# A change to a kernel

A Trainium2 kernel in raw Bass. Each change is traced through the code before it is run; then its result is given, and at the end why.

## The inputs

From the reference program:

~~~python
D_MODEL = 1024
BATCH = 1
SEQ = 512
DEPTH = 1
N_Q_HEADS = 16
N_KV_HEADS = 4
HEAD_DIM = 64
WINDOW = 128
ATTN_BLOCK = WINDOW
SSD_EXPAND = 2
D_INNER = SSD_EXPAND * D_MODEL
SSD_HEAD_DIM = 64
N_SSD_HEADS = D_INNER // SSD_HEAD_DIM
N_SSD_GROUPS = 4
D_STATE = 128
SSD_CONV = 4
CHUNK = 128
D_FF = 2816
FFN_CONV = 3
EPS = 1e-5
NEG = -1e30
Q_DIM = N_Q_HEADS * HEAD_DIM
KV_DIM = N_KV_HEADS * HEAD_DIM
BC_DIM = N_SSD_GROUPS * D_STATE
XBC_DIM = D_INNER + 2 * BC_DIM
IN_SPLITS = (Q_DIM, KV_DIM, KV_DIM, D_INNER, XBC_DIM, N_SSD_HEADS, D_MODEL, D_MODEL)
IN_DIM = sum(IN_SPLITS)
kernel_name = "hybrid_swa_sink_ssd_convffn"
_drawn_inputs = setup_inputs
def setup_inputs(seed: int = 0) -> dict:
    key = jax.random.key(seed)
    ks = jax.random.split(key, 24)
    f32 = jnp.float32
    nrm = lambda k, shape, scale: jax.random.normal(k, shape, f32) * scale
    dt0 = jnp.exp(jax.random.uniform(ks[9], (DEPTH, N_SSD_HEADS), f32,
                                     jnp.log(0.001), jnp.log(0.1)))
    return {
        "x": nrm(ks[0], (BATCH, SEQ, D_MODEL), 1.0),
        "norm1_w": 1.0 + nrm(ks[1], (DEPTH, D_MODEL), 0.02),
        "w_in": nrm(ks[2], (DEPTH, D_MODEL, IN_DIM), D_MODEL ** -0.5),
        "b_gate": nrm(ks[3], (DEPTH, 2 * D_MODEL), 0.02),
        "attn_sinks": nrm(ks[4], (DEPTH, N_Q_HEADS), 0.5),
        "w_attn_o": nrm(ks[5], (DEPTH, Q_DIM, D_MODEL), Q_DIM ** -0.5),
        "ssd_conv_w": nrm(ks[6], (DEPTH, SSD_CONV, XBC_DIM), SSD_CONV ** -0.5),
        "ssd_conv_b": nrm(ks[7], (DEPTH, XBC_DIM), 0.02),
        "dt_bias": dt0 + jnp.log(-jnp.expm1(-dt0)),
        "a_log": jnp.log(jax.random.uniform(ks[10], (DEPTH, N_SSD_HEADS), f32, 1.0, 16.0)),
        "d_skip": 1.0 + nrm(ks[11], (DEPTH, N_SSD_HEADS), 0.02),
        "ssd_norm_w": 1.0 + nrm(ks[12], (DEPTH, D_INNER), 0.02),
        "w_ssd_o": nrm(ks[13], (DEPTH, D_INNER, D_MODEL), D_INNER ** -0.5),
        "w_out": nrm(ks[14], (DEPTH, D_MODEL, D_MODEL), D_MODEL ** -0.5),
        "norm2_w": 1.0 + nrm(ks[15], (DEPTH, D_MODEL), 0.02),
        "w_up": nrm(ks[16], (DEPTH, D_MODEL, 2 * D_FF), D_MODEL ** -0.5),
        "ffn_conv_w": nrm(ks[17], (DEPTH, FFN_CONV, 2 * D_FF), FFN_CONV ** -0.5),
        "ffn_conv_b": nrm(ks[18], (DEPTH, 2 * D_FF), 0.02),
        "w_down": nrm(ks[19], (DEPTH, D_FF, D_MODEL), D_FF ** -0.5),
        "final_norm_w": 1.0 + nrm(ks[20], (D_MODEL,), 0.02),
    }
def setup_inputs(seed=0):
    import zlib
    import numpy as np
    out = dict(_drawn_inputs(seed))
    spreads = {}
    factors = {'norm1_w': 3.161,
     'b_gate': 8.0,
     'attn_sinks': 28.496,
     'ssd_conv_b': 3.838,
     'd_skip': 62.704,
     'ssd_norm_w': 5.556,
     'norm2_w': 4.27,
     'ffn_conv_b': 4.311,
     'final_norm_w': 8.709}
    for name, (base, spread) in spreads.items():
        noise = np.random.default_rng([zlib.crc32(name.encode()), seed]).standard_normal(out[name].shape)
        drawn = base * np.exp(spread * noise) if base else spread * noise
        out[name] = __import__('jax').numpy.asarray(drawn.astype(out[name].dtype))
    for name, factor in factors.items():
        out[name] = (out[name] * factor).astype(out[name].dtype)
    return out
~~~

## The kernel

This version passes the check below. Parts that the changes do not touch are left out, as marked.

~~~python
import concourse.bass as bass
from concourse import mybir
from contextlib import ExitStack
F32 = mybir.dt.float32
F32R = mybir.dt.float32r
I32 = mybir.dt.int32
ALU = mybir.AluOpType
ACT = mybir.ActivationFunctionType
AX = mybir.AxisListType
P = 128
SEQ, D = 512, 1024
NT = SEQ // P
KT = D // P
HQ, HKV, HD = 16, 4, 64
GQ = HQ // HKV
DI = 2 * D
NH, NG, NS = 32, 4, 128
HG = NH // NG
TG = DI // NG // P
XBC = DI + 2 * NG * NS
FF = 2816
FT = FF // P
EPS = 1e-5
NEG = -1e30
Q0 = 0
K0 = Q0 + HQ * HD
V0 = K0 + HKV * HD
Z0 = V0 + HKV * HD
X0 = Z0 + DI
B0 = X0 + DI
DT0 = X0 + XBC
GA0 = DT0 + NH
GS0 = GA0 + D
CH = 2048
VW = HKV * HD + NH
CHUNKS = [("vd", 0), ("vd", 1), ("k", 0)] + [("q", i) for i in range(4)]
CHUNKS += [("bc", i) for i in range(4)]
CHUNKS += [("xs", 0), ("xs", 1), ("z", 0), ("z", 1), ("xs", 2), ("xs", 3), ("z", 2), ("z", 3)]
for _i in range(4):
    CHUNKS += [("ga", _i), ("ao", _i)]
CHUNKS += [("xs", 4), ("xs", 5), ("z", 4), ("z", 5), ("xs", 6), ("xs", 7), ("z", 6), ("z", 7)]
CHUNKS += [("gs", i) for i in range(4)]
CHUNKS += [("so", fk) for fk in ((0, 0), (1, 0), (2, 0), (0, 1), (1, 1), (3, 0), (2, 1), (3, 1))]
SO_BANK = (0, 2, 4, 0)
CHUNKS += [("out", i) for i in range(4)]
CHUNKS += [("up", i) for i in range(22)]
CHUNKS += [("down", i) for i in range(12)]
AT = {ch: n for n, ch in enumerate(CHUNKS)}
UP0 = AT[("up", 0)]
UP_LOOP = (1, FT // 2 - 1)
def is_loop(kind, i):
    return kind == "up" and UP_LOOP[0] <= i // 2 < UP_LOOP[1]
def opens_loop(kind, i):
    return kind == "up" and i == 2 * UP_LOOP[0]
FORM_B = ("vd", "out", "down")
DONE = {}
_n = 0
for _c, (_kind, _i) in enumerate(CHUNKS):
    for _p in range(4 if _kind in FORM_B else 2):
        _n += 1
        DONE[_c, _p] = _n
    DONE[_c] = _n
_c2, _c3 = AT[("out", 2)], AT[("out", 3)]
for _p in range(4):
    DONE[_c2, _p], DONE[_c3, _p] = DONE[_c2 - 1] + 2 * _p + 1, DONE[_c2 - 1] + 2 * _p + 2
DONE[_c2] = DONE[_c2, 3]
N_ATT = NT * HKV
N_SSD = NG * NT
SLOTS = {"PE": 2, "ACT": 3, "DVE": 3, "POOL": 1}
ATT_STAGES = (
    ("PE", "scores", 1), ("PE", "probs_t", 5), ("PE", "values", 7), ("ACT", "own_scores", 1),
    ("ACT", "exponentials", 4), ("ACT", "probs_t_out", 7), ("ACT", "attended_hi", 10),
    ("DVE", "mask_and_max", 1), ("DVE", "probabilities", 4), ("DVE", "probs_t_own", 7),
    ("DVE", "attended_lo", 10), ("POOL", "probs_t_prev", 2))
SSD_STAGES = (
    ("PE", "x_and_bc", 1), ("PE", "products", 4), ("ACT", "load_decay", -7),
    ("ACT", "load_start_decay", 4), ("ACT", "bc_out", 1), ("ACT", "start_decay", 5),
    ("ACT", "squares", 7), ("ACT", "clamp_0", -3), ("ACT", "clamp_1", -2), ("ACT", "decay", -1), ("DVE", "x_dt", 2),
    ("DVE", "decayed_cb", 3), ("DVE", "new_state", 5), ("DVE", "gated_y", 5), ("POOL", "mask_cb", 0),
    ("POOL", "x_skip_term", 1), ("POOL", "sum_tiles", 1))
RIDES = {}
def ride(engine, slot, what, n):
    RIDES.setdefault((engine, slot), []).append((n, what))
def first_unit(n):
    if n < N_SSD // 2:
        return 2 * AT[("ga", 0)] + 2.125 * n
    return 2 * AT[("xs", 6)] - 1 + 1.875 * (n - N_SSD // 2)
for _n in range(N_ATT):
    for _e, _w, _v in ATT_STAGES:
        ride(_e, int((2 * AT[("bc", 0)] - 4.5 + 1.5 * _n) * SLOTS[_e]) + _v, _w, _n)
for _n in range(N_SSD):
    for _e, _w, _v in SSD_STAGES:
        ride(_e, int(first_unit(_n) * SLOTS[_e]) + _v, _w, _n)
for _g in range(NG):
    _n = _g * NT + NT - 1
    _u = int(first_unit(_n)) + 4
    _last = _g == NG - 1
    _u += 0 if _last else 1
    ride("PE", 2 * _u - 1, "sum_features", _n)
    ride("PE", 2 * _u + (3 if _last else 5), "spread_rms", _n)
    for _k in range(TG + 2):
        _at = _u + (min(_k, 1) if _last else _k + (_k > 0))
        ride("ACT", 3 * _at + 2, "group_norm", (_g, _k))
        ride("DVE", 3 * _at + (4 if not _last and _k == 0 else 2), "group_norm", (_g, _k))
_u = 2 * AT[("q", 1)] + 1
ride("PE", 2 * _u + 1, "cumulated_decay", -2)
ride("PE", 2 * _u + 5, "cumulated_decay", -1)
ride("ACT", 3 * _u + 2, "cumulated_decay", -2)
ride("DVE", 3 * _u + 8, "cumulated_decay", -1)
ride("ACT", 3 * _u + 11, "end_decays", -1)
ride("DVE", 3 * _u + 14, "end_decays", -1)
def rides_at(engine, c, u, slot=0):
    return sorted(RIDES.get((engine, SLOTS[engine] * (2 * c + u) + slot), []),
                  key=lambda r: r[0] if isinstance(r[0], int) else r[0][0] * NT + NT - 1.5)
def att_step(n):
    return 2 * (n // 8) + n % 2, (n % 8) // 2
def hybrid_layer(nc, x, norm1_w, w_in, b_gate, attn_sinks, w_attn_o, ssd_conv_w, ssd_conv_b, dt_bias,
                 a_log, d_skip, ssd_norm_w, w_ssd_o, w_out, norm2_w, w_up, ffn_conv_w, ffn_conv_b,
                 w_down, final_norm_w, out):
    ctx = ExitStack()
    with ctx:
        base = 16512
        def sb(name, shape, kb, dt=F32):
            return nc.alloc_sbuf_tensor_at(name, shape, dt, offset=base + int(kb * 1024))
        xn_hi = sb("xn_hi", [P, KT, SEQ], 0, F32R)
        xn_lo = sb("xn_lo", [P, KT, SEQ], 16, F32R)
        raw = sb("w_raw", [P, 2, CH], 32)
        whi = sb("w_hi", [P, 2, CH], 48, F32R)
        wlo = sb("w_lo", [P, 2, CH], 64, F32R)
        xs = sb("xs", [P, 16, SEQ], 80)
        y_hi = sb("y_hi", [P, 16, SEQ], 80, F32R)
        sz = sb("sz", [P, 16, SEQ], 112)
        y_lo = sb("y_lo", [P, 16, SEQ], 112, F32R)
        bc = sb("bc", [P, 2 * NG, SEQ], 144)
        qT = sb("qT", [P, 8, SEQ], 160)
        a_hi = sb("a_hi", [P, 8, SEQ], 160, F32R)
        a_lo = sb("a_lo", [P, 8, SEQ], 96, F32R)
        kT = sb("kT", [P, 2, SEQ], 176)
        v = sb("v", [P, NT, HKV * HD], 180)
        cacc = sb("conv_acc", [P, 2, SEQ], 184)
        cth = sb("conv_tanh", [P, 2, SEQ], 188)
        xnat = sb("x_nat", [P, NT, D], 112)
        xsc = sb("x_scaled", [P, 2, D], 128)
        junk = sb("junk", [P, D], 136)
        stage = sb("param_rows", [P, 3, P], 140)
        dskb = sb("d_skip_rows", [P, NH], 141.5)
        n1row = sb("norm1_row", [P, D], 144)
        sp = [sb(f"softplus{i}", [P, NT * NH], 112 + 0.5 * i) for i in range(6)]
        acsT = sb("acs_t", [NH, SEQ], 116)
        S = sb("scores", [P, 2, GQ, P], 128)
        Pr = sb("probs", [P, 2, GQ, P], 132)
        pt = sb("probs_t", [P, GQ, P], 136)
        ptc = sb("probs_t_cur", [P, 2, GQ, P], 138)
        ptp_of = [sb(f"probs_t_prev{i}", [P, GQ, P], o) for i, o in enumerate((142, 203.5))]
        ag_of = [sb(f"decay{i}", [P, 3, HG, P], o) for i, o in enumerate((128, 160))]
        xc_of = [sb(f"xdt{i}", [P, SEQ], o) for i, o in enumerate((140, 172))]
        xcd_of = [sb(f"xdt_decayed{i}", [P, SEQ], o) for i, o in enumerate((142, 174))]
        e2 = sb("decay_off", [P, TG, P], 176)
        st = sb("state", [P, SEQ], 178)
        yo = sb("y_off", [P, SEQ], 180)
        bncb = sb("b_nat_cb", [P, 2 * P], 182)
        sq2 = sb("y_sq_sums", [P, NT, P], 203.5)
        sq1 = sb("y_sq_pair", [P, 2 * P], 205.5)
        mix_hi = sb("mix_hi", [P, KT, SEQ], 144, F32R)
        mix_lo = sb("mix_lo", [P, KT, SEQ], 160, F32R)
        h = sb("h", [P, NT, D], 0)
        hn_hi = sb("hn_hi", [P, KT, SEQ], 16, F32R)
        hn_lo = sb("hn_lo", [P, KT, SEQ], 80, F32R)
        hsc = sb("h_scaled", [P, 2, D], 100)
        n2row = sb("norm2_row", [P, D], 108)
        hjunk = sb("h_junk", [P, D], 96)
        act_hi = sb("act_hi", [P, FT, SEQ], 96, F32R)
        act_lo = sb("act_lo", [P, FT, SEQ], 140, F32R)
        ga2 = sb("gated", [P, 2, SEQ], 203.5)
        fnw = sb("final_norm_row", [P, D], 16)
        fo = sb("final_out", [P, NT, D], 80)
        fjunk = sb("f_junk", [P, 512], 28)
        ident = sb("ident", [P, P], 192)
        ones = sb("ones", [P, P], 192.5)
        tri = sb("tri", [P, P], 193)
        mprevT = sb("mask_prev_t", [P, P], 194)
        mprev = sb("mask_prev", [P, P], 194.5, I32)
        negt = sb("neg_tile", [P, P], 195)
        pcol = sb("param_cols", [P, 3, P], 195.5)
        small = sb("small", [P, 512], 197)
        dt = sb("dt", [P, NT, NH], 199)
        nacs = sb("neg_acs", [P, NT, NH], 199.5)
        cdec = sb("chunk_decay", [P, NT, NH], 193.5)
        dsk = sb("d_cols", [P, 16], 200.25)
        dtr = sb("dt_raw", [P, NT, NH], 200.5)
        nA = sb("neg_a", [P, NH], 201)
        dtb = sb("dt_bias", [P, NH], 201.25)
        cwh = sb("half_conv", [P, P], 201.5)
        fwh = sb("half_ffn", [P, 4, FT], 202)
        bgh = sb("half_gate_bias", [P, 16], 202.5)
        PS = ctx.enter_context(nc.psum_tensor("banks", [P, 8, 512], F32))
        NX = XBC // P
        PARAM_SIZES = (5 * NX, 4 * FT + 32, 4 * FT)
        CW = lambda k, t: cwh[:, k * NX + t:k * NX + t + 1]
        CB = lambda t: cwh[:, 4 * NX + t:4 * NX + t + 1]
        bg0 = 4 * FT
        snw = pcol[:, 1, bg0 + 16:bg0 + 32]
        def FW(k, j, f):
            if j:
                return fwh[:, k, bass.ds(f, 1)]
            return pcol[:, 1 + k // 2, bass.ds((k % 2) * 2 * FT + f, 1)]
        ss, sd, rs = small[:, 0:8], small[:, 8:16], small[:, 16:24]
        mx, m_, nm, rsum, es, den, rden = [small[:, 104 + 8 * k:112 + 8 * k].rearrange("p (b j) -> p b j", b=2)
                                           for k in range(7)]
        snk = small[:, 52:68]
        epsc = small[:, 68:69]
        ddt = small[:, 320:320 + NT * NH].rearrange("p (t h) -> p t h", t=NT)
        fss, fsd, frs = small[:, 80:84], small[:, 84:88], small[:, 88:92]
        gsd, grs = small[:, 172:176], small[:, 176:180]
        fhs, fhb = small[:, 160:164], small[:, 164:168]
        acs = small[:, 192:192 + NT * NH]
        hss, hsd, hrs = small[:, 92:96], small[:, 96:100], small[:, 100:104]
        acs_d = nc.dram_tensor("acs_scratch", [NH, SEQ], F32, kind="Internal").ap()
        mixa_d = nc.dram_tensor("mixa_scratch", [KT, P, SEQ], F32, kind="Internal").ap()
        gs_d = nc.dram_tensor("gs_scratch", [KT, P, SEQ], F32, kind="Internal").ap()
        PARAM_ROWS = [
            (stage[0:96, 0, :], ssd_conv_w[0].rearrange("k (t p) -> (k t) p", p=P)),
            (stage[96:120, 0, :], ssd_conv_b[0].rearrange("(t p) -> t p", p=P)),
            (stage[0:88, 1, :], ffn_conv_w[0, 0:2].rearrange("k (t p) -> (k t) p", p=P)),
            (stage[88:104, 1, :], b_gate[0].rearrange("(t p) -> t p", p=P)),
            (stage[104:120, 1, :], ssd_norm_w[0].rearrange("(t p) -> t p", p=P)),
            (stage[0:44, 2, :], ffn_conv_w[0, 2].rearrange("(t p) -> t p", p=P)),
            (stage[44:88, 2, :], ffn_conv_b[0].rearrange("(t p) -> t p", p=P)),
            (dtb[:, :], dt_bias[0].unsqueeze(0).broadcast_to([P, NH])),
            (nA[:, :], a_log[0].unsqueeze(0).broadcast_to([P, NH])),
            (dskb[:, :], d_skip[0].unsqueeze(0).broadcast_to([P, NH])),
            (snk, attn_sinks[0].unsqueeze(0).broadcast_to([P, HQ])),
        ]
        def sem(name):
            return ctx.enter_context(nc.semaphore(name))
        n1_in, n2_in = sem("norm1_in"), sem("norm2_in")
        x_in = [sem(f"x_in{t}") for t in range(NT)]
        params_in = sem("params_in")
        w_in_slot = [sem(f"w_loaded{i}") for i in range(2)]
        w_rounded, w_split = sem("w_rounded"), sem("w_split")
        consts = sem("consts")
        pcols_t, pcols = sem("param_transposed"), sem("params_ready")
        gemm_done = sem("gemm_done")
        n_sq, n_sd, n_rs, n_sc, n_tp, n_hi, n_lo = [sem("n_" + s) for s in (
            "squared", "root", "rstd", "scaled", "transposed", "hi", "lo")]
        n_tab = sem("root_table")
        qk_ready = sem("qk_ready")
        v_ready = sem("v_ready")
        spc, spa, spd, da_ready = sem("softplus_abs"), sem("softplus_exp"), sem("softplus_steps"), sem("da_ready")
        acs_mm, acs_ev, acs_out, acs_tp, acs_nat = [sem("acs_" + s) for s in ("mm", "copied", "stored", "t", "nat")]
        c_acc, c_tap, c_tanh, c_out = [sem("conv_" + s) for s in ("bias", "tap", "tanh", "out")]
        z_tanh, z_out = sem("z_tanh"), sem("z_out")
        g_tanh, ao_out, gs_tanh = sem("ga_tanh"), sem("ao_gated"), sem("gs_tanh")
        ao_sp = [sem(f"ao_spilled{j}") for j in range(2)]
        gs_sp = [sem(f"gs_spilled{j}") for j in range(2)]
        a_sc, a_cur, a_sel, a_max, a_m, a_nm, a_exp, a_es, a_den, a_rd, a_pr = [sem("att_" + s) for s in (
            "scores", "cur", "selected", "max", "m", "negm", "exp", "sink", "den", "rden", "probs")]
        a_df = sem("att_sinkdiff")
        a_tp, a_pt, a_ptc, a_ptp, a_pv, a_oh, a_ol = [sem("att_" + s) for s in (
            "transposed", "pt", "ptc", "ptp", "pv", "hi", "lo")]
        d_ab = [sem(f"ssd_acs_in{i}") for i in range(3)]
        d_e2 = sem("ssd_acs2_in")
        (d_x, d_bc, d_bcs, d_cbm, d_seg, d_exp, d_m, d_e2x, d_dd, d_de, d_cd, d_ddt, d_xc, d_xcd, d_dxs, d_stm,
         d_mm, d_yo, d_yd, d_yx, d_y, d_sq, d_s1, d_s2, d_sum, d_stp) = [sem("ssd_" + s) for s in (
             "xs_t", "b_cb", "b_cb_copied", "cb_masked", "seg", "exp", "m", "e2", "dd", "dexp", "cdec", "ddt", "xc", "xcd",
             "x_skip", "st_scaled", "diag", "yoff", "yadd", "yskip", "y", "sq", "sq1", "sq2", "sum", "state")]
        g_bc = sem("gnorm_broadcast")
        g_sd, g_rs, g_w, g_hi, g_lo = [sem("gnorm_" + s) for s in ("root", "rstd", "weighted", "hi", "lo")]
        so_in = [sem(f"so_in{j}") for j in range(2)]
        so_g, so_a, so_hi, so_lo = [sem("so_" + s) for s in ("gated", "added", "hi", "lo")]
        h_in = sem("h_x_in")
        h_add = sem("h_added")
        u_acc, u_tap, u_tanh, u_silu, u_mul, u_hi, u_lo = [sem("up_" + s) for s in (
            "bias", "tap", "tanh", "silu", "mul", "hi", "lo")]
        dn_add = sem("down_added")
        f_sq, f_sd, f_rs, f_out, fnw_in = [sem("final_" + s) for s in ("squared", "root", "rstd", "weighted", "row_in")]
        f_st, f_bias = sem("final_stored"), sem("final_first_half")
        win = w_in[0]
        def down_tiles(i):
            sizes = (3, 3, 4, 4, 4, 4)
            kc = i % 6
            return sum(sizes[:kc]), sizes[kc]
        def chunk_dmas(c):
            kind, i = CHUNKS[c]
            slot = raw[:, c % 2, :]
            def cols(w, k0, nk, c0, nc_):
                return w[k0 * P:(k0 + nk) * P, c0:c0 + nc_].rearrange("(t p) n -> p t n", p=P)
            a = slot.rearrange("p (t n) -> p t n", t=KT)
            b = slot.rearrange("p (t n) -> p t n", t=4)
            if kind == "k":
# ... lines 291 to 300 left out
            if kind == "vd":
                s = slot[:, 0:4 * VW].rearrange("p (t n) -> p t n", t=4)
                return [(s[:, :, 0:HKV * HD], cols(win, 4 * i, 4, V0, HKV * HD)),
                        (s[:, :, HKV * HD:VW], cols(win, 4 * i, 4, DT0, NH))]
            c0 = {"bc": B0, "xs": X0, "z": Z0, "ga": GA0, "gs": GS0}.get(kind)
            if c0 is not None:
                return [(a, cols(win, 0, KT, c0 + 256 * i, 256))]
# ... lines 308 to 325 left out
        def tiles_in(c):
            kind, i = CHUNKS[c]
            if kind == "vd":
                return 4, VW
            if kind == "down":
                return down_tiles(i)[1], 512
            return (4, 512) if kind == "out" else (KT, 256)
        def halves(c):
            n, w = tiles_in(c)
            return (0, (n // 2) * w), ((n // 2) * w, n * w)
# ... lines 336 to 341 left out
        def first_pair(it):
            return isinstance(it, int) and it == 0
        def tile_of(buf, f):
            return buf[:, f, :] if isinstance(f, int) else buf[:, bass.ds(f, 1), :].rearrange("p one l -> p (one l)")
# ... lines 346 to 348 left out
            def load_up(it, j):
                c = UP0 + j
                slot = raw[:, c % 2, :].rearrange("p (t n) -> p t n", t=KT)
                eng.wait_ge(w_split, 4 * it + 2 * (c - 1))
                src = w_up[0][:, bass.ds(256 * it + j * FF, 256)].rearrange("(t p) n -> p t n", p=P)
                eng.dma_start(slot, src).then_inc(w_in_slot[c % 2], 16)
# ... lines 355 to 388 left out
        def _(eng):
            n = [0]
            def made(ins):
                n[0] += 1
                ins.then_inc(consts, 1)
# ... lines 394 to 413 left out
            for c, (kind, i) in enumerate(CHUNKS):
# ... lines 415 to 426 left out
                for u in range(2):
# ... lines 428 to 430 left out
                    if kind == "gs":
                        eng.wait_ge(gs_tanh, 2 * i + u + 1)
                        eng.dma_start(gs_d[2 * i + u], cth[:, u, :]).then_inc(gs_sp[u], 16)
                    for n, what in rides_at("POOL", c, u):
                        if what == "probs_t_prev":
                            eng.wait_ge(a_pt, n + 1)
                            if n >= 2:
# ... lines 438 to 463 left out
        def _(eng):
            A = nc.scalar
            def split(c, pairs=0):
                eng.wait_ge(w_in_slot[c % 2], 16 * pairs + loads_before[c])
                if c >= 2:
                    eng.wait_ge(gemm_done, 4 * pairs + DONE[c - 2])
                for lo_, hi_ in halves(c):
                    A.activation(whi[:, c % 2, lo_:hi_], raw[:, c % 2, lo_:hi_], ACT.Copy).then_inc(w_rounded, 1)
            def norm_square(t, k, src, scratch, total, root):
                if k:
                    eng.wait_ge(n_sq, k)
                A.activation(scratch, src[:, t, :], ACT.Square, accum_out=total[:, t:t + 1]).then_inc(n_sq, 1)
                eng.wait_ge(n_sq, k + 1)
                A.activation(root[:, t:t + 1], total[:, t:t + 1], ACT.Sqrt, bias=epsc, scale=1.0 / D).then_inc(n_sd, 1)
            def norm_round(t, k, hi):
                for hf in range(2):
                    eng.wait_ge(n_tp, 2 * k + hf + 1)
                    A.activation(hi[:, hf * KT // 2:(hf + 1) * KT // 2, t * P:(t + 1) * P],
                                 PS[:, 4 + 2 * (t % 2) + hf, :].rearrange("p (k l) -> p k l", l=P),
                                 ACT.Copy).then_inc(n_hi, 1)
            def rides(c, u, slot):
                for n, what in rides_at("ACT", c, u, slot):
# ... lines 486 to 488 left out
                    elif what == "end_decays":
                        eng.wait_ge(d_dd, 1)
                        A.activation(ddt, ddt, ACT.Exp).then_inc(d_de, 1)
                        A.activation(cdec[:, :, :], cdec[:, :, :], ACT.Exp).then_inc(d_cd, 1)
                    elif what == "own_scores":
                        eng.wait_ge(a_sc, n + 1)
                        if n >= 2:
                            eng.wait_ge(a_exp, GQ * (n - 1))
                        sv = PS[:, 2 + 2 * (n % 2):4 + 2 * (n % 2), :].rearrange("p b (j s) -> p (b j) s", j=2)
                        A.activation(S[:, n % 2, :, :], sv[:, :, P:2 * P], ACT.Copy).then_inc(a_cur, 1)
                    elif what == "exponentials":
                        eng.wait_ge(a_nm, n + 1)
                        if n >= 2:
# ... lines 502 to 506 left out
                        A.activation(es[:, n % 2, :], es[:, n % 2, :], ACT.Exp).then_inc(a_es, 1)
                    elif what == "probs_t_out":
                        eng.wait_ge(a_tp, n + 1)
                        if n:
                            eng.wait_ge(a_ptc, n)
                            eng.wait_ge(a_ptp, n)
                        A.activation(pt[:, :, :], PS[:, 6, :].rearrange("p (j q) -> p j q", j=GQ),
                                     ACT.Copy).then_inc(a_pt, 1)
                    elif what == "attended_hi":
                        if n % 2 == 0:
                            continue
                        g, b = att_step(n)
                        eng.wait_ge(a_pv, n // 2 + 1)
                        A.activation(a_hi[:, (g // 2) * GQ:(g // 2) * GQ + GQ, b * P:(b + 1) * P],
                                     PS[:, 7, :].rearrange("p (j q) -> p j q", j=GQ),
                                     ACT.Copy).then_inc(a_oh, 1)
                    elif what == "load_decay":
                        g, cc = n // NT, n % NT
                        if n == 0:
                            eng.wait_ge(acs_out, 16)
                            eng.wait_ge(a_ol, N_ATT // 2)
                        if n == 8:
                            eng.wait_ge(gemm_done, DONE[AT[("ao", 3)]])
# ... lines 530 to 702 left out
        def _(eng):
            V = nc.vector
            def bcast(cols, n, width):
                return cols.unsqueeze(2).broadcast_to([P, n, width])
            def split(c, pairs=0):
                if c == 2:
                    eng.wait_ge(w_split, 4)
                for k, (lo_, hi_) in enumerate(halves(c)):
                    eng.wait_ge(w_rounded, 4 * pairs + (2 * c + k + 1))
                    V.tensor_tensor(wlo[:, c % 2, lo_:hi_], raw[:, c % 2, lo_:hi_], f32(whi[:, c % 2, lo_:hi_]),
                                    ALU.subtract).then_inc(w_split, 1)
            def norm_scale(t, k, src, root, inv, dst, row):
                eng.wait_ge(n_sd, k + 1)
                V.reciprocal(inv[:, t:t + 1], root[:, t:t + 1]).then_inc(n_rs, 1)
                eng.wait_ge(n_rs, k + 1)
                if t == 0:
                    eng.wait_ge(n2_in if k else n1_in, 16)
                if k >= 2:
                    eng.wait_ge(n_tp, 2 * (k - 1))
                V.scalar_tensor_tensor(out=dst[:, t % 2, :], in0=src[:, t, :], scalar=inv[:, t:t + 1], in1=row[:, :],
                                       op0=ALU.mult, op1=ALU.mult).then_inc(n_sc, 1)
            def norm_lo(t, k, hi, lo):
                for hf in range(2):
                    eng.wait_ge(n_hi, 2 * k + hf + 1)
                    part = (slice(0, P), slice(hf * KT // 2, (hf + 1) * KT // 2), slice(t * P, (t + 1) * P))
                    V.tensor_tensor(lo[part], PS[:, 4 + 2 * (t % 2) + hf, :].rearrange("p (k l) -> p k l", l=P),
                                    f32(hi[part]), ALU.subtract).then_inc(n_lo, 1)
            def final_tile(t):
                if t == 0:
                    eng.wait_ge(fnw_in, 16)
                eng.wait_ge(f_sd, t + 1)
                V.reciprocal(frs[:, t:t + 1], fsd[:, t:t + 1]).then_inc(f_rs, 1)
                eng.wait_ge(f_rs, t + 1)
                for nh in range(2):
                    half_ = slice(nh * 512, nh * 512 + 512)
                    V.scalar_tensor_tensor(out=fo[:, t, half_], in0=h[:, t, half_], scalar=frs[:, t:t + 1],
                                           in1=fnw[:, half_], op0=ALU.mult, op1=ALU.mult).then_inc(f_out, 1)
            n_yo = n_yx = n_stm = 0
            def rides(c, u, slot):
                nonlocal n_yo, n_yx, n_stm
                for n, what in rides_at("DVE", c, u, slot):
                    if what == "group_norm":
                        gg, part = n
# ... lines 746 to 804 left out
                    elif what == "probs_t_own":
# ... lines 806 to 808 left out
                        V.tensor_tensor(ptc[:, n % 2, :, :], pt[:, :, :], tri[:, :].unsqueeze(1).broadcast_to([P, GQ, P]),
                                        ALU.mult).then_inc(a_ptc, 1)
                    elif what == "attended_lo":
                        if n % 2 == 0:
                            continue
# ... lines 814 to 894 left out
            for c, (kind, i) in enumerate(CHUNKS):
# ... lines 896 to 905 left out
                if kind == "vd" and i == 1:
# ... lines 907 to 924 left out
                    X = dtr[:, :, :].rearrange("p t h -> p (t h)")
# ... lines 926 to 931 left out
                    def chained(ins):
                        nonlocal n_sp
                        n_sp += 1
                        ins.then_inc(spd, 1)
                        eng.wait_ge(spd, n_sp + 1)
# ... lines 937 to 1027 left out
        def _(eng):
            T = nc.tensor
            freed_by = {}
            def take(b, sem_, value):
                if b in freed_by:
                    eng.wait_ge(*freed_by[b])
                freed_by[b] = (sem_, value)
            def three(out_, w, m, first, last):
                T.matmul(out_, w[0], m[0], start=first, stop=False)
                T.matmul(out_, w[0], m[1], start=False, stop=False)
                return T.matmul(out_, w[1], m[0], start=False, stop=last)
            def norm_transposes(t, k, src):
                b = 4 + 2 * (t % 2)
                if k == 0:
                    eng.wait_ge(consts, 11)
                eng.wait_ge(n_sc, k + 1)
                for hf in range(2):
                    take(b + hf, n_lo, 2 * k + hf + 1)
                    for j in range(4):
                        kt = 4 * hf + j
                        ins = T.transpose(PS[:, b + hf, j * P:(j + 1) * P], src[:, t % 2, kt * P:(kt + 1) * P], ident[:, :])
                    ins.then_inc(n_tp, 1)
            def rides(c, u, slot):
                for n, what in rides_at("PE", c, u, slot):
                    g, cc = n // NT, n % NT
                    tok = slice(cc * P, (cc + 1) * P)
# ... lines 1054 to 1060 left out
                    if what == "cumulated_decay" and n == -1:
# ... lines 1062 to 1066 left out
                        T.matmul(PS[:, 3, NT * NH:2 * NT * NH], ones[:, :], sp[5][:, :], start=True,
                                 stop=True).then_inc(acs_tp, 1)
                    if what == "scores" and n % 2 == 0:
                        g, b_ = att_step(n)
                        if n % 8 == 0:
# ... lines 1072 to 1076 left out
                        for j in range(GQ):
                            c0 = (j % 2) * 2 * P + (0 if b_ else P)
                            for hh in range(2):
# ... lines 1080 to 1083 left out
                                if j == GQ - 1:
                                    ins.then_inc(a_sc, 1)
                    if what == "probs_t":
                        eng.wait_ge(a_pr, n + 1)
                        take(6, a_pt, n + 1)
                        for j in range(GQ):
                            ins = T.transpose(PS[:, 6, j * P:(j + 1) * P], Pr[:, n % 2, j, :], ident[:, :])
                        ins.then_inc(a_tp, 1)
                    if what == "values" and n % 2:
                        g, b_ = att_step(n - 1)
                        eng.wait_ge(a_ptc, n + 1)
# ... lines 1095 to 1103 left out
                        ins.then_inc(a_pv, 1)
                    if what == "x_and_bc":
                        eng.wait_ge(c_out, 8 + 4 * (g + 1))
                        take(2, d_xcd, n + 1)
# ... lines 1108 to 1112 left out
                        T.matmul(PS[:, 3, P:2 * P], bc[:, g, tok], bc[:, NG + g, tok], start=True,
                                 stop=True).then_inc(d_bc, 1)
                    if what == "products":
                        ag, xc, xcd = ag_of[n // 8], xc_of[n // 8], xcd_of[n // 8]
                        if cc < NT - 1:
# ... lines 1118 to 1163 left out
            def up_unit(it, j, u):
                c = UP0 + j
                eng.wait_ge(u_tap, 8 * it + 2 * (2 * j + u) - 6)
                for kt in range(KT):
                    if u == 0 and kt in (0, KT // 2):
                        eng.wait_ge(w_split, 4 * it + 2 * c + 1 + (kt > 0))
                    w_ = slice(kt * 256 + u * P, kt * 256 + (u + 1) * P)
                    ins = three(PS[:, 2 * j + u, :], (whi[:, c % 2, w_], wlo[:, c % 2, w_]),
                                (hn_hi[:, kt, :], hn_lo[:, kt, :]), kt == 0, kt == KT - 1)
                ins.then_inc(gemm_done, 1)
# ... lines 1174 to 1176 left out
            for c, (kind, i) in enumerate(CHUNKS):
# ... lines 1178 to 1232 left out
                for u in range(2):
# ... lines 1234 to 1247 left out
                    elif kind == "ao":
                        take(b, ao_out, 2 * i + u + 1)
                        mh, ml = a_hi, a_lo
                        if i == 0 and u == 0:
                            eng.wait_ge(a_ol, N_ATT // 2)
                    elif kind == "gs":
                        take(b, gs_tanh, 2 * i + u + 1)
# ... lines 1255 to 1282 left out
_INS = ["x", "norm1_w", "w_in", "b_gate", "attn_sinks", "w_attn_o", "ssd_conv_w", "ssd_conv_b", "dt_bias",
        "a_log", "d_skip", "ssd_norm_w", "w_ssd_o", "w_out", "norm2_w", "w_up", "ffn_conv_w", "ffn_conv_b",
        "w_down", "final_norm_w"]
def kernel(**inputs):
# ... lines 1287 to 1292 left out
    for name in _INS:
        a = _np.ascontiguousarray(inputs[name])
        arrays[f"in_{name}"] = a
        args.append(nc.dram_tensor(f"in_{name}", a.shape, _mybir.dt.from_np(a.dtype), kind="ExternalInput").ap())
    out = nc.dram_tensor("out_0", (1, SEQ, D), F32, kind="ExternalOutput").ap()
# ... lines 1298 to 1301 left out
~~~

## The check

Each version is built for the chip and then run in the instruction-level simulator with its race detector on. The run must end, and the outputs must be finite and agree with the reference within bounds. A version can fail by a data race, a semaphore race, a deadlock, NaN or inf, wrong values, a read of memory that it has not written, or a refusal by the build. The simulator fills memory that was never written with NaN and refuses most reads of bytes that still belong to an earlier tile.

## Change 1, to the kernel above

~~~diff
--- before.py
+++ after.py
@@ -68,12 +68,12 @@
 N_SSD = NG * NT
 SLOTS = {"PE": 2, "ACT": 3, "DVE": 3, "POOL": 1}
 ATT_STAGES = (
-    ("PE", "scores", 1), ("PE", "probs_t", 5), ("PE", "values", 7), ("ACT", "own_scores", 1),
-    ("ACT", "exponentials", 4), ("ACT", "probs_t_out", 7), ("ACT", "attended_hi", 10),
+    ("PE", "scores", 1), ("PE", "probs_t", 5), ("PE", "values", 8), ("ACT", "own_scores", 1),
+    ("ACT", "exponentials", 4), ("ACT", "probs_t_out", 7), ("ACT", "attended_hi", 12),
     ("DVE", "mask_and_max", 1), ("DVE", "probabilities", 4), ("DVE", "probs_t_own", 7),
-    ("DVE", "attended_lo", 10), ("POOL", "probs_t_prev", 2))
+    ("DVE", "attended_lo", 12), ("POOL", "probs_t_prev", 2))
 SSD_STAGES = (
-    ("PE", "x_and_bc", 1), ("PE", "products", 4), ("ACT", "load_decay", -7),
+    ("PE", "x_and_bc", 0), ("PE", "products", 4), ("ACT", "load_decay", -7),
     ("ACT", "load_start_decay", 4), ("ACT", "bc_out", 1), ("ACT", "start_decay", 5),
     ("ACT", "squares", 7), ("ACT", "clamp_0", -3), ("ACT", "clamp_1", -2), ("ACT", "decay", -1), ("DVE", "x_dt", 2),
     ("DVE", "decayed_cb", 3), ("DVE", "new_state", 5), ("DVE", "gated_y", 5), ("POOL", "mask_cb", 0),
~~~

### Trace

1. The diff.
 - ATT_STAGES, PE: `values` 7→8. It touches bank 7, waits on `a_ptc`, increments `a_pv`.
 - ATT_STAGES, ACT: `attended_hi` 10→12. It reads bank 7, writes `a_hi`, waits on `a_pv`, increments `a_oh`.
 - ATT_STAGES, DVE: `attended_lo` 10→12. It writes `a_lo` and is tied to `a_ol`.
 - SSD_STAGES, PE: `x_and_bc` 1→0. It writes banks 2 and 3, increments `d_bc`, and its `take(2, d_xcd, n + 1)` sets the reuse wait.

2. Chunk numbering. vd 0-1, k 2, q 3-6, bc 7-10, the eight xs/z chunks 11-18, ga0 19, ao0 20. So `2 * AT[("bc", 0)] - 4.5 + 1.5 * n` = 9.5 + 1.5n, and `first_unit(n)` = 38 + 2.125n for n < 8.

3. PE order of `values`. The base is 19 + 3n, so `values` n moves from 26+3n to 27+3n. For n=1 the slot is 30, shared with `probs_t` of n=2 (24+6). Does the transpose now come first? `rides_at` sorts by n, so `values` 1 still precedes `probs_t` 2. For n=7 the slot is 48, with `probs_t` 8 also at 48, same order. For n=15 it is 72 (unit 36, slot 0), before ao0 at unit 40. Scores of even n sit at 20+3n: 20, 26, 32, 38, never between old and new places. The relative order of attention work on PE holds.

4. ACT order of `attended_hi`. The base is int(28.5 + 4.5n).
 - n=1: base 33, slot 43→45.
 - n=7: base 60, slot 70→72.
 - n=15: base int(96.0)=96, slot 106→108. That is unit 36, slot 0, in chunk 18; before it was unit 35, slot 1, in chunk 17.
 The pieces of one engine keep their own order. Bank 7 is refilled by `values` n+2 six PE slots (three units) later. `values` n=1 is in unit 15 and its evacuation at ACT slot 45 is in unit 15 as well; the next `values` is at slot 36, unit 18. That spacing alone gives no cycle; the wait before the refill is in left-out lines.

5. Does anything on ACT between slots 106 and 108 depend on attention being finished? `load_decay` with offset -7: for n=0 the base is int(38*3)=114, slot 107 (unit 35, slot 2, chunk 17). Its printed lines are:
 `if n == 0: eng.wait_ge(acs_out, 16)` and `eng.wait_ge(a_ol, N_ATT // 2)`, which is `a_ol >= 8`.
 Before the change, slot 106 (`attended_hi` 15) came ahead of 107. Now 108 comes after 107.

6. Can `a_ol` reach 8 without `attended_hi` 15? `attended_lo` skips even n (`if n % 2 == 0: continue`), so only n = 1, 3, ..., 15 can give increments: eight in all, and the wait wants all eight. The eighth is the low part of n=15, at DVE slot 108. The lines that compute it are left out. A high/low split needs the rounded high part first: `norm_lo` shows the same form, waiting on `n_hi` before subtracting `f32(hi[part])`. `a_hi` for n=15 is written only by ACT's `attended_hi`, whose `.then_inc(a_oh, 1)` is the natural signal for that subtraction. If DVE waits there for the eighth `a_oh`, the cycle is: ACT slot 107 waits for `a_ol` 8; DVE waits for `a_oh` 8; ACT would issue that at slot 108, behind the blocked wait. The ACT stream is in order and cannot pass a wait.

7. Could sorting rescue it? `rides_at` sorts only inside one slot; 107 and 108 are different slots, even different chunks. The callers of `rides(c, u, slot)` are partly left out, but slot 2 of chunk 17 preceding slot 0 of chunk 18 is the plain numbering.

8. `x_and_bc` at offset 0. n=0: slot 76; it waits for `c_out` 12, which bc (8) and xs0-1 (4) supply long before. n=1: slot 80, tied with `products` 0 (76+4), and sorting puts `products` 0 first. n=4: 93 against `products` 3 at 92. In the second half the base is 2*(2*31-1)=122; n=9 is int(129.5)... correction: 2*(61+1.875)=125.75, slot 125, against `products` 8 at 126. There the two exchange order. Bank 2 reuse waits for `d_xcd` of n=8; whether that or bank 3's unseen wait depends on `products` 8 lies in left-out lines. It is reached much later than slot 107.

9. Weighing. The first obstacle is ACT slot 107, where the wait for all eight `a_ol` precedes the evacuation that the eighth needs. It holds on every schedule, since it is program order on one engine. The exchange in step 8 is only possible and later. The forecast is a hang near the start of chunk 18, with ACT and DVE waiting on each other.

Verdict before the run: it deadlocks (chance of passing: 3 in 100).

### Result

The version deadlocked.

~~~text
DeadlockException: Deadlock detected!
simulate(): machine quiescent with 15 timeline(s) still parked — deadlock:
  Core 0: ACT waits for DVE, DVE waits for ACT.
  The program has branches, so an instruction said to be still to come may never run.
  Core 0: ACT is stuck at I-1143 (DMACopy, kernel.py:533): att_lo (Sem165) is 7 and must be >= 8. DVE I-2800 (TensorTensor, kernel.py:818) would add 1, but comes 2 instructions af
~~~

## Trying a fix

Steps 5 to 7 found it: ACT's I-1143, the `load_decay` DMA, needs att_lo 8 and sees 7; DVE I-2800 is the missing add. The message is cut. `load_decay` 0 must follow slot 108; offset -6 ties and sorts first, so -5 is needed.

~~~diff
--- before.py
+++ after.py
@@ -74,5 +74,5 @@
     ("DVE", "attended_lo", 12), ("POOL", "probs_t_prev", 2))
 SSD_STAGES = (
-    ("PE", "x_and_bc", 0), ("PE", "products", 4), ("ACT", "load_decay", -7),
+    ("PE", "x_and_bc", 0), ("PE", "products", 4), ("ACT", "load_decay", -5),
     ("ACT", "load_start_decay", 4), ("ACT", "bc_out", 1), ("ACT", "start_decay", 5),
     ("ACT", "squares", 7), ("ACT", "clamp_0", -3), ("ACT", "clamp_1", -2), ("ACT", "decay", -1), ("DVE", "x_dt", 2),
~~~

`load_decay` 0 moves to ACT slot 109, behind `attended_hi` 15 at 108 and ahead of `clamp_0` 0 at 111. The eighth `a_ol` no longer depends on a blocked stream. Later loads only move behind work of earlier steps. The main risk is hidden: on PE, `x_and_bc` 9 and 13, at slots 125 and 140, now precede `products` 8 and 12 at 126 and 141, and left-out waits may count on the old order. Chance of passing: 66 in 100.

The patched version passed the check.

The run confirms that slot 109 ends the deadlock and that the PE exchanges pass the simulator; it proves nothing for a chip, where the patched version was not run. The wait stays, so the fault is cured. Every `load_decay` gives up two slots of lead, though n = 0 alone needed it. "-5 is needed" holds for that entry; `attended_hi` 15 at slot 106 would also stand ahead of the load; with `values` 15 at PE slot 72 it rests on waits in left-out lines. "only move behind work of earlier steps" guesses at left-out chunk work.

## Why change 1 failed

A wait must stand, on an in-order stream, behind every instruction of that stream that its count needs. For a wait that counts all items of a phase, that includes the stream's own part in the last item, where the count needs that part. The rule comes from the code's slot order and the message. Offset 10 kept it before the change, by a single slot. A chip would hang too: the Trainium skill's hang page lists an unsatisfiable set of semaphore waits as a cause (not run).

The trace in hindsight. The forecast was right. Step 5 decided it. Step 6 inferred DVE's wait on `a_oh` from `norm_lo`, since its lines are left out. Step 7 rested on partly unseen callers, and the result agrees with its order.

Step 3 writes the slot of `probs_t` 2 as "24+6"; it is base 25 and offset 5, and the sum of 30 is right. Step 4 holds a false sentence, "The pieces of one engine keep their own order." On ACT, `attended_hi` 1 moves from slot 43 to 45 and so passes `probs_t_out` 2 at int(37.5) + 7 = 44; every odd n up to 13 does the same, and on DVE `attended_lo` passes `probs_t_own` likewise. The patched version keeps offset 12 for these n, so this exchange is not the fault.

Step 8's exchange recounts correctly: `x_and_bc` 9 at PE slot 125, `products` 8 at 126. It missed that `x_and_bc` 13 at 140 now comes before `products` 12 at 141, and also before `sum_features` 11 at 141 (2 * 71 - 1). The patched version keeps `("PE", "x_and_bc", 0)` and so has all three exchanges, and it passed the check, which settles that doubt for the simulator.

To carry over. When stage offsets move in a slot table, compute the last item's new slot on each engine and compare it with the slot of every wait on that engine that counts all of those items, such as the first wait of the next phase. A wait that counts only some items needs the same comparison with the last item that it counts.
